# A change to a kernel

A Trainium2 kernel in raw Bass. Each change is traced through the code before it is run; then its result is given, and at the end why.

## The inputs

From the reference program:

~~~python
D_MODEL = 1024
BATCH = 1
SEQ = 256
DEPTH = 2
GRID_W = 64
CTX_LEN = 256
N_MIXERS = 2
N_GDN_LAYERS = (DEPTH + 1) // 2
N_SWA_LAYERS = DEPTH // 2
GDN_HEADS = 8
GDN_DK = D_MODEL // GDN_HEADS
GDN_DV = GDN_DK
GDN_WIDTH = GDN_HEADS * GDN_DK
GDN_CONV = 5
GDN_CHUNK = 64
GDN_IN_WIDTH = 4 * GDN_WIDTH + 4 * GDN_HEADS
SWA_Q_HEADS = 16
SWA_KV_HEADS = 4
SWA_GROUP = SWA_Q_HEADS // SWA_KV_HEADS
SWA_HEAD_DIM = D_MODEL // SWA_Q_HEADS
SWA_Q_WIDTH = SWA_Q_HEADS * SWA_HEAD_DIM
SWA_KV_WIDTH = SWA_KV_HEADS * SWA_HEAD_DIM
WINDOW = 128
ATTN_BLOCK = 128
ROPE_BASE = 10000.0
ROPE_AXIS_DIM = SWA_HEAD_DIM // 2
PEER_HEADS = 8
N_KEYS = 128
N_EXPERTS = N_KEYS * N_KEYS
PEER_TOPK = 16
PEER_D_KEY = 256
PEER_HALF = PEER_D_KEY // 2
PEER_BLOCK = 128
ADA_CHUNKS = 6
RMS_EPS = 1e-6
NEG_INF = -1e30
F32 = jnp.float32
DEPTH_2 = 1
EPS = 1e-6
ROPE_THETA = 10000.0
NEG = -1e30
M_HEADS = 4
M_DQK = 64
M_DV = 128
M_CHUNK = 64
M_CONV = 4
M_QK = M_HEADS * M_DQK
M_V = M_HEADS * M_DV
def setup_inputs(seed=0):
    out = dict(first_inputs(seed))
    for name, value in second_inputs(seed + 1).items():
        if name != "x":
            out[name + "_2"] = value
    return out
def setup_inputs(seed=0):
    import zlib
    import numpy as np
    out = dict(_drawn_inputs(seed))
    spreads = {}
    factors = {'norm1_g': 3.672,
     'gdn_norm_g': 4.63,
     'swa_sinks': 64.0,
     'norm1_w_2': 4.556,
     'm_conv_b_2': 64.0,
     'm_igate_b_2': 64.0,
     'm_out_norm_w_2': 23.82,
     'q_norm_w_2': 8.0,
     'kcmp_norm_w_2': 41.208,
     'kslc_norm_w_2': 22.202,
     'kwin_norm_w_2': 8.0,
     'cmp_k_pe_2': 50.835,
     'cmp_v_pe_2': 36.863,
     'merge_gate_b_2': 22.861,
     'norm2_w_2': 11.156,
     'ffn_conv_b_2': 22.906}
    for name, (base, spread) in spreads.items():
        noise = np.random.default_rng([zlib.crc32(name.encode()), seed]).standard_normal(out[name].shape)
        drawn = base * np.exp(spread * noise) if base else spread * noise
        out[name] = jnp.asarray(drawn.astype(out[name].dtype))
    for name, factor in factors.items():
        out[name] = (out[name] * factor).astype(out[name].dtype)
    return out
~~~

## The kernel

This version passes the check below. Parts that the changes do not touch are left out, as marked.

~~~python
from contextlib import ExitStack
import numpy as np
import concourse.bass as bass
from concourse import mybir
F32 = mybir.dt.float32
F32R = mybir.dt.float32r
U32 = mybir.dt.uint32
BF16 = mybir.dt.bfloat16
ALU = mybir.AluOpType
ACT = mybir.ActivationFunctionType
AX = mybir.AxisListType
MUL, ADD, SUB, MAX = ALU.mult, ALU.add, ALU.subtract, ALU.max
# ... lines 13 to 24 left out
        self.after = {}
# ... lines 26 to 28 left out
    def then_inc(self, signal, event, by=1):
        signal.value += by
        signal.after[event] = signal.value
        if self.ins is not None:
            self.ins.then_inc(signal.handle, by)
# ... lines 34 to 38 left out
    def wait_ge(self, signal, event):
        if not self.real:
            return
        value = signal.after[event]
        if self.past.get(signal, 0) < value:
            self.e.wait_ge(signal.handle, value)
            self.past[signal] = value
# ... lines 46 to 49 left out
class Vec(Queue):
    def tt(self, out, a, b, op):
        return Op(self.e.tensor_tensor(out, a, b, op) if self.real else None)
    def ts(self, out, a, s1, s2, op0, op1=None):
        if not self.real:
            return Op(None)
        if op1 is None:
            return Op(self.e.tensor_scalar(out, a, s1, s2, op0))
        return Op(self.e.tensor_scalar(out, a, s1, s2, op0, op1))
# ... lines 59 to 62 left out
    def cp(self, out, a):
        return Op(self.e.tensor_copy(out, a) if self.real else None)
# ... lines 65 to 85 left out
    def cp(self, out, a, scale=1.0):
        return Op(self.e.activation(out, a, ACT.Copy, scale=scale) if self.real else None)
class Pe(Queue):
    def mm(self, out, l, r, start, stop, skip=False):
        return Op(self.e.matmul(out, l, r, start=start, stop=stop, skip_group_check=skip) if self.real else None)
# ... lines 91 to 93 left out
        self.mm(out, l[0], r[0], start, False, skip=skip)
        self.mm(out, l[0], r[1], False, False, skip=skip)
        return self.mm(out, l[1], r[0], False, stop, skip=skip)
# ... lines 97 to 123 left out
def plan(d):
    out = []
    def add(name, n, lead=(), order=None, whole=False):
        for i in order or range(n):
            src = d[name]
            for j in lead:
                src = src[j]
            out.append(((name, *lead, i), src[i], 1024, whole))
# ... lines 132 to 176 left out
    def alloc(self, stack, name, shape, dt=F32):
        size = 4
        for n in shape[1:]:
            size *= n
        at = self.at
        self.at = (at + size + 31) // 32 * 32
        assert self.at <= self.top, (name, self.at)
        stack.callback(self.back, at)
        if name not in self.made:
            self.made[name] = self.nc.alloc_sbuf_tensor_at(name, list(shape), dt, offset=at)
        return self.made[name]
# ... lines 188 to 215 left out
        bank = [ctx.enter_context(nc.psum_tensor(f"ps{i}", [128, 512], F32)) for i in range(8)]
# ... lines 217 to 220 left out
def issue(nc, d, mem, S, bank, real, ctx):
# ... lines 222 to 226 left out
    alloc = mem.alloc
    def pair(st, name, shape):
        return alloc(st, name + "h", shape, F32R), alloc(st, name + "l", shape, F32R)
    def bc(ap, shape):
        return ap.broadcast_to(shape)
    def v4(ps):
        return ps[:, :].rearrange("p (c t) -> p c t", c=4)
# ... lines 234 to 255 left out
    ident, ones, bones, iota, hot = cc("ident"), cc("ones"), cc("bones"), cc("iota"), cc("hot")
# ... lines 257 to 274 left out
    before, pair_of, pair_before = {}, {}, {}
# ... lines 276 to 278 left out
        before[i] = inside.get(slot(i))
# ... lines 280 to 317 left out
    def lo_to(i, last=None):
        while split["lo"] < min(rank[i] + AHEAD, len(splits)):
            t = splits[split["lo"]]
            if t > i + REACH or last is not None and t > last:
                break
            split["lo"] += 1
            k, w = pair_of[t], stream[t][2]
            e = dve if lo_signal(t) is s_lo_dve else pool
            e.wait_ge(s_hi, t)
            e.tt(lo[:, k, 0:w], slots[slot(t)][:, 0:w], hi[:, k, 0:w].bitcast(F32), SUB).then_inc(lo_signal(t), t)
# ... lines 328 to 362 left out
    def tok_pe(name, n, steps, h, tiles, ps, free):
        c = 0
        for j, w in enumerate(steps):
# ... lines 366 to 370 left out
            for q in range(w):
                ws = (x[0][:, q * n:(q + 1) * n], x[1][:, q * n:(q + 1) * n])
                for tt in tiles:
                    ts = slice(tt * 128, (tt + 1) * 128)
# ... lines 375 to 405 left out
    def norm_apply(name, h, a, z, spans):
        def low(c):
# ... lines 408 to 495 left out
    def gdn_project(qT, kT, vT, zT, decay, gc):
# ... lines 497 to 501 left out
        with ExitStack() as st:
# ... lines 503 to 518 left out
            def tensor():
# ... lines 520 to 530 left out
                def spread(j):
# ... lines 532 to 536 left out
                    pe.mm(bank[6 + j % 2][:, :], bc(ident[0:8, k:k + 1], (8, 128)), inv[j // 8][0:8, :], True,
                          True).then_inc(s_norm, ("spread", j))
# ... lines 539 to 624 left out
            def vector():
# ... lines 626 to 628 left out
                def conv(n):
# ... lines 630 to 634 left out
                    dve.ts(x[:, :, :], p, cw[:, 5 * n + 2:5 * n + 3], None, MUL).then_inc(s_conv, (n, 2))
                    before_ = 2
                    for q in (0, 1, 3, 4):
# ... lines 638 to 641 left out
                        dve.stt(x[:, :, to], p[:, :, of], cw[:, 5 * n + q:5 * n + q + 1], x[:, :, to], MUL,
                                ADD).then_inc(s_conv, (n, q) if q < 4 else n)
# ... lines 644 to 647 left out
                def scale(j):
                    dve.wait_ge(s_norm, ("spread", j))
                    dve.tt(qk[j], qk[j], bank[6 + j % 2][:, :], MUL).then_inc(s_inv, j)
                for n in range(32):
                    lo_to(w_in[n])
                    if n == 1:
                        dve.wait_ge(s_wab, 0)
                        dve.tt(wab[1][:, :, :], raw_ab, wab[0][:, :, :].bitcast(F32), SUB).then_inc(s_gate, "wab")
# ... lines 656 to 660 left out
                    if n == AB + 1:
# ... lines 662 to 664 left out
                        dve.tt(tx[0][:, :, :], ab[:, :, 0:16], bc(sm("dtb").unsqueeze(1), full), ADD).then_inc(s_gate, "biased")
                    if n == AB + 3:
                        dve.wait_ge(s_exp, "ln")
                        dve.stt(tx[0][:, :, :], tx[0][:, :, :], 0.0, tx[2][:, :, :], MAX, ADD).then_inc(s_gate, "softplus")
                        dve.wait_ge(s_gate, "softplus")
                        dve.stt(g[:, :, :], tx[0][:, :, :], -1.0, bc(ea[:, :].unsqueeze(1), full), MUL, MUL).then_inc(s_gate, "g")
                    if n == AB + 6:
# ... lines 672 to 677 left out
                        dve.tt(kd[:, :, :], Gl[:, :, :], Gc[:, :, :], SUB).then_inc(s_gate, "kd")
# ... lines 679 to 697 left out
    def gdn_heads(qT, kT, vT, decay, gc):
        O = vT
        g, beta, Gc, nGc, Gl, cd, eG, bG, kd = decay
        s_mm, s_copy, s_vec, s_mask = S("head_mm"), S("head_copied"), S("head_vec"), S("head_masked")
        with ExitStack() as st:
# ... lines 703 to 718 left out
            def tensor(hd):
# ... lines 720 to 725 left out
                op.then_inc(s_mm, (hd, "kv"))
# ... lines 727 to 730 left out
                op.then_inc(s_mm, (hd, "kk"))
                for dr in range(2):
# ... lines 733 to 736 left out
                    op.then_inc(s_mm, (hd, "decay", dr))
                    yield True
                yield True
                for dr in range(2):
# ... lines 741 to 744 left out
                    op.then_inc(s_mm, (hd, "flip", 0, dr))
                yield True
                for s in range(1, 7):
                    for dr in range(2):
# ... lines 749 to 754 left out
                        op.then_inc(s_mm, (hd, "Y", s, dr))
                    yield True
                    for dr in range(2):
# ... lines 758 to 762 left out
                        op.then_inc(s_mm, (hd, "XT", s, dr))
                    yield True
                    if s < 6:
                        for dr in range(2):
# ... lines 767 to 769 left out
                            op.then_inc(s_mm, (hd, "flip", s, dr))
                        yield True
                for dr in range(2):
# ... lines 773 to 775 left out
                    op.then_inc(s_mm, (hd, "w", dr))
                    yield True
                first = True
                for n in range(4):
                    for dr in range(2):
# ... lines 781 to 790 left out
                        op.then_inc(s_mm, (hd, "vn", n, dr))
                    yield True
                    for dr in range(2):
                        c = order[dr][n]
                        pe.wait_ge(s_copy, (hd, "vn", n, dr))
                        if n < 3:
                            if dr == 1:
                                pe.wait_ge(s_copy, (hd, "vn", n, 0))
                            pe.mm(ps[3 if dr == 0 else 1][:, 0:128], DT[:, dr, c], vn[:, n % 2, dr], True,
                                  True).then_inc(s_mm, (hd, "S", n, dr))
                        op = pe.mm(ps[0][:, cs[c]], vn[:, n % 2, dr], aq[:, dr, c], first, False, skip=True)
                        first = False
                        if n:
                            op = pe.mm(ps[0][:, cs[c]], D[:, :, n - 1][:, dr], qd[:, dr, c], False, False, skip=True)
                        op.then_inc(s_mm, (hd, "o", n, dr))
                    yield True
            def scalar(hd):
                D, DT, LM, X, XT_, bv, aq, qd, kt, vn, ps = parts(hd)
                yield True
                for dr in range(2):
                    col = dr * 8 + hd
                    act.wait_ge(s_vec, (hd, "DT", dr))
                    act.act(qd[:, dr], v4(ps[dr]), ACT.Exp).then_inc(s_copy, (hd, "eG", dr))
# ... lines 814 to 820 left out
                for s in range(1, 7):
                    for dr in range(2):
                        act.wait_ge(s_mm, (hd, "Y", s, dr))
                        if s == 1:
                            act.wait_ge(s_vec, (hd, "aq", dr))
                        act.cp(DT[:, dr], v4(ps[dr])).then_inc(s_copy, (hd, "Y", s, dr))
                    yield True
                    yield True
                    if s < 6:
                        for dr in range(2):
                            act.wait_ge(s_mm, (hd, "flip", s, dr))
                            act.cp(X[:, dr], v4(ps[dr])).then_inc(s_copy, (hd, "X", s, dr))
                        yield True
                for dr in range(2):
                    act.wait_ge(s_mm, (hd, "w", dr))
                    act.cp(X[:, dr], v4(ps[2 + dr]), scale=-1.0).then_inc(s_copy, (hd, "w", dr))
                    yield True
                for n in range(4):
                    for dr in range(2):
                        act.wait_ge(s_mm, (hd, "vn", n, dr))
# ... lines 841 to 843 left out
            def vector(hd):
                D, DT, LM, X, XT_, bv, aq, qd, kt, vn, ps = parts(hd)
                dve.wait_ge(s_mm, (hd, "kv"))
                dve.cp(kt[:, :, :], v4(ps[0])).then_inc(s_vec, (hd, "kt"))
# ... lines 848 to 852 left out
                for dr in range(2):
                    dve.wait_ge(s_mm, (hd, "decay", dr))
                    m1, m2 = ("U", "L") if dr == 0 else ("L", "U")
                    if hd >= 2:
                        dve.wait_ge(s_mm, (hd - 2, "o", 3, 1))
                    dve.tt(D[:, dr], v4(ps[dr]), bc(gk(m1).unsqueeze(1), full), ADD)
                    dve.tt(DT[:, dr], v4(ps[dr]), bc(gk(m2).unsqueeze(1), full), SUB).then_inc(s_vec, (hd, "DT", dr))
# ... lines 860 to 862 left out
                    dve.wait_ge(s_mm, (hd, "kk"))
# ... lines 864 to 866 left out
                    dve.tt(aq[:, dr], v4(ps[3]), DT[:, dr], MUL).then_inc(s_vec, (hd, "aq", dr))
                    dve.tt(qd[:, dr], qd[:, dr], qT[:, hd, :].rearrange("p (c t) -> p c t", c=4), MUL).then_inc(s_vec, (hd, "qd", dr))
                yield True
                for dr in range(2):
                    dve.wait_ge(s_mask, (hd, 0, dr))
                    dve.tt(X[:, dr], bc(ident.unsqueeze(1), full), D[:, dr], SUB).then_inc(s_vec, (hd, "X0", dr))
                    dve.wait_ge(s_mm, (hd, "flip", 0, dr))
                    dve.cp(XT_[:, dr], v4(ps[dr])).then_inc(s_vec, (hd, "XT", 0, dr))
                yield True
                for s in range(1, 7):
                    yield True
                    for dr in range(2):
                        dve.wait_ge(s_mm, (hd, "XT", s, dr))
                        dve.tt(XT_[:, dr], XT_[:, dr], v4(ps[2 + dr]), SUB).then_inc(s_vec, (hd, "XT", s, dr))
# ... lines 881 to 883 left out
                for dr in range(2):
# ... lines 885 to 887 left out
                    dve.tt(LM[:, dr], kt[:, :, :], bc(bG[:, :, col:col + 1], full), MUL).then_inc(s_vec, (hd, "kbg", dr))
                    dve.tt(DT[:, dr], kt[:, :, :], bc(kd[:, :, col:col + 1], full), MUL).then_inc(s_vec, (hd, "kd", dr))
                    yield True
                for n in range(4):
                    yield True
                    if n < 3:
                        for dr in range(2):
# ... lines 895 to 897 left out
                            dve.wait_ge(s_mm, (hd, "S", n, dr))
                            if n == 0:
                                op = dve.cp(D[:, :, n][:, dr], b[:, 0:128])
                            else:
                                dve.wait_ge(s_vec, (hd, "S", n - 1, dr))
                                op = dve.stt(D[:, :, n][:, dr], D[:, :, n - 1][:, dr], cd[:, c, col:col + 1],
                                             b[:, 0:128], MUL, ADD)
                            op.then_inc(s_vec, (hd, "S", n, dr))
                    yield True
                dve.wait_ge(s_mm, (hd, "o", 3, 1))
                dve.cp(O[:, hd, :], ps[0][:, :]).then_inc(s_vec, (hd, "out"))
            def masks(hd):
# ... lines 910 to 913 left out
                for dr in range(2):
                    pool.wait_ge(s_vec, (hd, "LM", dr))
                    pool.tt(D[:, dr], LM[:, dr], bc(gk(f"m{dr}0").unsqueeze(1), full), MUL).then_inc(s_mask, (hd, 0, dr))
                yield True
                for s in range(1, 7):
                    for dr in range(2):
                        if s == 1:
                            pool.wait_ge(s_vec, (hd, "X0", dr))
                        else:
                            pool.wait_ge(s_mm, (hd, "Y", s - 1, dr))
                        pool.tt(D[:, dr], LM[:, dr], bc(gk(f"m{dr}{s}").unsqueeze(1), full), MUL).then_inc(s_mask, (hd, s, dr))
# ... lines 925 to 933 left out
    def gdn_norms(st, name, srcs, scales, then=None, finish=()):
# ... lines 935 to 949 left out
        def tensor():
# ... lines 951 to 957 left out
            for j in range(n):
                if j >= 4:
                    pe.wait_ge(s_inv, (name, j - 4))
                for c in range(4):
                    op = pe.mm(bank[1 + j % 4][:, c * 128:(c + 1) * 128],
                               bc(cols[:, 4 * j + c:4 * j + c + 1], (128, 128)), ident, True, True)
                op.then_inc(s_sum, (name, "spread", j))
        def vector():
            dve.wait_ge(s_sq, (name, "root"))
            dve.rcp(cols[:, :], cols[:, :]).then_inc(s_inv, (name, "inverse"))
            for j, x in enumerate(srcs):
                dve.wait_ge(s_sum, (name, "spread", j))
# ... lines 970 to 978 left out
    def gdn_out(O, zT):
        s_oh, s_ol, s_add = S("gdn_out_hi"), S("gdn_out_lo"), S("gdn_added")
        first = at[("gdn_out", 0)]
        with ExitStack() as st:
            OP = pair(st, "h_o", [128, 8, 512])
            def gated(n):
                dve.wait_ge(S("gdn_norm_inverse"), ("h_n", n))
                dve.stt(O[:, n, :], O[:, n, :], sm("gng")[:, 0:1], zT[:, n, :], MUL, MUL).then_inc(s_ol, ("gated", n))
                if n:
                    low(n - 1)
            def low(n):
                dve.wait_ge(s_oh, n)
                dve.tt(OP[1][:, n, :], O[:, n, :], OP[0][:, n, :].bitcast(F32), SUB).then_inc(s_ol, n)
# ... lines 992 to 995 left out
            gdn_norms(st, "h_n", [O[:, n, :] for n in range(8)], [(0, 8, 1 / 128.0, eps[:, 0:1])], then=gated,
                      finish=(round_, lambda: low(7)))
            g0, g1 = mods(0, 0, 0)[2], mods(0, 0, 1)[2]
            def tensor():
# ... lines 1000 to 1002 left out
                for n in proj_pe([first + n for n in range(8)], OP, 0, 512, lambda n: bank[n % 4], free):
# ... lines 1004 to 1007 left out
            def scalar():
                for n in range(8):
                    hi_to(first + n)
# ... lines 1011 to 1016 left out
            def vector():
                for n in range(8):
                    lo_to(first + n)
                    ps = bank[n % 4]
                    dve.wait_ge(s_used, first + n)
                    dve.stt(XT[:, n, 0:256], ps[:, 0:256], g0[:, n:n + 1], XT[:, n, 0:256], MUL, ADD)
                    dve.stt(XT[:, n, 256:512], ps[:, 256:512], g1[:, n:n + 1], XT[:, n, 256:512], MUL, ADD).then_inc(s_add, n)
# ... lines 1024 to 1026 left out
    def peer(l, a, z, name, then, late=False):
        w = z - a
        nt = w // 128
        halves = [(b, b + 256, mods(l, 1, b // 256)) for b in range(a, z, 256)]
        A = mem.hbm(f"{name}A", (16, 128, 8, w))
        G = mem.hbm(f"{name}G", (w // 32, 128, 128, 32))
        with ExitStack() as st:
            h = pair(st, f"{name}h", [128, 8, w])
# ... lines 1035 to 1040 stand in the diff
            spans = [(b, e, m[0], m[1]) for b, e, m in halves]
            hi_to(at[("wq", l, 0)])
            norm_high(name, h, a, spans)
            norm_inverse(name, w)
# ... lines 1045 to 1051 stand in the diff
        s_gg = [S("gates_loaded0"), S("gates_loaded1")]
        def load(k):
            act.dma(Ag[k % 2][:, :, :], A[k]).then_inc(s_ag[k % 2], (name, k), 16)
# ... lines 1055 to 1065 stand in the diff
        used = [0]
        def scr(n):
            at_ = used[0]
            used[0] += n
            return R[:, at_:at_ + n]
# ... lines 1071 to 1080 stand in the diff
        cand = second[:, 4608:5632].rearrange("p (t c) -> p t c", t=4)
        cr = second[:, 5632:6656].rearrange("p (t c) -> p t c", t=4)
        v = scr(256 * nt).rearrange("p (t n k) -> p t n k", t=nt, n=16)
        ix = scr(256 * nt).rearrange("p (t n k) -> p t n k", t=nt, n=16)
        ixf = scr(256 * nt).rearrange("p (t n k) -> p t n k", t=nt, n=16)
        tv = scr(128 * nt).rearrange("p (t h k) -> p t h k", t=nt, h=8)
        ti = scr(128 * nt).rearrange("p (t h k) -> p t h k", t=nt, h=8)
        ab = scr(128 * nt)
# ... lines 1089 to 1094 stand in the diff
        tiu = ti.bitcast(U32)
        abu = ab.bitcast(U32)
        tvf = tv.rearrange("p t h k -> p (t h) k")
        sf = ssum.rearrange("p t h -> p (t h)")
# ... lines 1099 to 1114 stand in the diff
                pe.wait_ge(s_q, (name, n))
                if n >= 2:
                    pe.wait_ge(s_q, (name, "score", n - 2))
                for tt in range(nt):
                    op = pe.mm(bank[n % 2][:, tt * 128:(tt + 1) * 128], qs[n % 3][:, tt * 128:(tt + 1) * 128],
# ... lines 1120 to 1123 left out
                    pe.wait_ge(s_q, (name, n - 4))
            for n in proj_pe(wq, h, 0, w, lambda n: bank[4 + n % 4], free, normed(name), 3):
                if n == 2:
                    match(0)
                match(n - 1)
# ... lines 1129 to 1138 stand in the diff
                ps = bank[4 + i % 4]
                if i < 4:
                    pe.wait_ge(s_q, (name, 12 + i))
                else:
                    pe.wait_ge(s_gelu, (name, i - 4))
# ... lines 1144 to 1147 left out
                if i == turn_at:
                    pe.wait_ge(s_pick, (name, "gate"))
                    for q, (src, dst) in enumerate(turned):
                        for t in range(nt):
                            op = pe.tr(bank[q][:, t * 128:(t + 1) * 128], src[:, t].rearrange("p h k -> p (h k)"), ident)
                        op.then_inc(s_turn, (name, q))
                for g in behind.get(i, ()):
                    if g == 0:
# ... lines 1156 to 1162 stand in the diff
                    s_q, (name, "score", n))
            def put(g):
                b = g // 8
# ... lines 1166 to 1173 stand in the diff
                    act.wait_ge(s_put, (name, g))
                    act.dma(G[b], stage[b % 2]).then_inc(s_stage[b % 2], (name, b), 16)
            def spill(i):
                act.wait_ge(s_gelu, (name, i))
                act.dma(A[i // 8][:, i % 8, :], ga[i % 3][:, :]).then_inc(s_spill[i % 3], (name, i), 16)
# ... lines 1179 to 1187 left out
            for i in range(128):
                hi_to(u[i])
                if i:
                    spill(i - 1)
                act.wait_ge(s_used, u[i])
# ... lines 1193 to 1202 stand in the diff
                if i == fetch:
                    for b in range(w // 32 - 2, w // 32):
                        act.wait_ge(s_stage[b % 2], (name, b))
                    for j in range(13, 16):
                        act.wait_ge(s_spill[j % 3], (name, j))
# ... lines 1208 to 1215 stand in the diff
                op = dve.max8(val(s, 0), src(s))
            op.then_inc(s_top, (*tag, "max"))
            dve.wait_ge(s_top, (*tag, "max"))
            for s in sets:
                dve.index8(idx(s, 0), val(s, 0), src(s))
# ... lines 1221 to 1231 left out
        def vector():
            for hh in range(8):
                n = 2 * hh
                dve.wait_ge(s_q, (name, "score", n + 1))
                topk((name, "keys", hh), [(t, m) for t in range(nt) for m in range(2)],
                     lambda s, k: v[:, s[0], n + s[1], w8[k]], lambda s, k: ixu[:, s[0], n + s[1], w8[k]],
                     lambda s: Sc[:, s[0], n + s[1], :], lambda s: Sr[:, s[0], s[1], :])
                for t in range(nt):
                    op = dve.tt(cand[:, t].rearrange("p (a b) -> p a b", a=16),
                                bc(v[:, t, n, :].unsqueeze(2), (128, 16, 16)),
                                bc(v[:, t, n + 1, :].unsqueeze(1), (128, 16, 16)), ADD)
                op.then_inc(s_top, (name, "cand", hh))
                dve.wait_ge(s_top, (name, "cand", hh))
                topk((name, "pairs", hh), [(t, hh) for t in range(nt)],
                     lambda s, k: tv[:, s[0], s[1], w8[k]], lambda s, k: tiu[:, s[0], s[1], w8[k]],
                     lambda s: cand[:, s[0], :], lambda s: cr[:, s[0], :])
            dve.cp(top, tv[:, :, :, 0].rearrange("p t h -> p (t h)")).then_inc(s_pick, (name, "top"))
            dve.cp(ixf, ixu).then_inc(s_pick, (name, "ixf"))
            pos = tiu.rearrange("p t h k -> p (t h k)")
            dve.wait_ge(s_pick, (name, "top"))
            dve.tt(tvf, tvf, bc(top.unsqueeze(2), (128, 8 * nt, 16)), SUB).then_inc(s_pick, (name, "shifted"))
            for q, (val, op_) in enumerate(((4, ALU.logical_shift_right), (15, ALU.bitwise_and))):
                dve.wait_ge(s_pick, (name, "ixf") if q == 0 else (name, "part", 0))
                dve.ts(abu, pos, val, None, op_).then_inc(s_pick, (name, "bits", q))
                dve.wait_ge(s_pick, (name, "bits", q))
                dve.cp(ap[q].rearrange("p t h k -> p (t h k)"), abu).then_inc(s_pick, (name, "part", q))
            dve.wait_ge(s_pick, (name, "part", 1))
            i16 = iota[:, 0:16].unsqueeze(1)
            units = [(t, q) for t in range(nt) for q in range(2)]
            def equal(j):
                t, q = units[j]
                if j >= 4:
                    dve.wait_ge(s_pick, (name, "sel", j - 4))
                dve.tt(eqs[j % 4].rearrange("p h k a -> p (h k) a"),
                       bc(ap[q][:, t].rearrange("p h k -> p (h k)").unsqueeze(2), (128, 128, 16)),
                       bc(i16, (128, 128, 16)), ALU.is_equal).then_inc(s_pick, (name, "eq", j))
            def times(j):
                t, q = units[j]
                dve.wait_ge(s_pick, (name, "eq", j))
                dve.tt(eqs[j % 4], eqs[j % 4], bc(ixf[:, t, q:16:2, :].unsqueeze(2), (128, 8, 16, 16)), MUL).then_inc(
                    s_pick, (name, "times", j))
            def add(j):
                t, q = units[j]
                dve.wait_ge(s_pick, (name, "times", j))
                dve.red(sel[q][:, t].rearrange("p h k -> p (h k)"),
                        eqs[j % 4].rearrange("p h k a -> p (h k) a"), ADD).then_inc(s_pick, (name, "sel", j))
            for j in range(2 * nt + 2):
                if j < 2 * nt:
                    equal(j)
                if 1 <= j < 2 * nt + 1:
                    times(j - 1)
                if j >= 2:
                    add(j - 2)
            dve.wait_ge(s_exp, name)
            dve.red(sf, tvf, ADD).then_inc(s_pick, (name, "sum"))
            dve.wait_ge(s_pick, (name, "sum"))
            dve.rcp(sf, sf).then_inc(s_pick, (name, "inverse"))
            dve.wait_ge(s_pick, (name, "inverse"))
            dve.tt(tvf, tvf, bc(sf.unsqueeze(2), (128, 8 * nt, 16)), MUL).then_inc(s_pick, (name, "gate"))
            for i, (src, dst) in enumerate(turned):
# ... lines 1292 to 1308 stand in the diff
            for i in range(128):
                lo_to(u[i], u[127])
        tensor()
        scalar()
        low()
# ... lines 1314 to 1319 stand in the diff
        w = 128 * nt
        per = 512 // w
        v = [at[("v", l, i)] for i in range(128)]
        def acc(m):
            return bank[m // per][:, (m % per) * w:(m % per + 1) * w]
        def tensor():
            for i in range(128):
# ... lines 1327 to 1329 left out
                for m in range(8):
                    if i == 0 and 4 <= m // per:
                        pe.wait_ge(S("expert_gelu"), (name, 120 + m // per))
# ... lines 1333 to 1336 left out
                norm_sum(after, c, 0, w, b_sum)
        def scalar():
            for i in range(128):
                hi_to(v[i])
# ... lines 1341 to 1346 stand in the diff
            for c in range(8):
                norm_square(after, c, 0, w, lambda c: act.wait_ge(s_res, (name, c)))
            norm_root(after, 0, w, b_sum)
        def vector():
            def weigh(i):
                k = i // 8
                if i % 8 == 0:
                    dve.wait_ge(s_ag[k % 2], (name, k))
                    dve.wait_ge(s_gg[k % 2], (name, k))
                x = Ag[k % 2][:, i % 8, :]
                xt = x.rearrange("p (b t) -> p b t", t=32)
                dve.tt(xt, xt, Gg[k % 2][:, :, i % 8, :], MUL).then_inc(s_act, (name, "gated", i))
                if i >= 2:
                    dve.wait_ge(s_used, v[i - 2])
                dve.wait_ge(s_act, (name, "gated", i))
                p = av[i % 2]
# ... lines 1363 to 1370 stand in the diff
                lo_to(v[i])
                if late:
                    late[1](i)
            dve.wait_ge(s_used, v[127])
            for m in range(8):
                for b, e, (_, _, gate) in halves:
                    c = b - halves[0][0]
                    op = dve.stt(XT[:, m, b:e], acc(m)[:, c:c + 256], gate[:, m:m + 1], XT[:, m, b:e], MUL, ADD)
# ... lines 1379 to 1382 left out
    def ada_late(st):
        s_load = [S(f"late_loaded{i}") for i in range(4)]
        s_row, s_silu, s_dot = S("late_cond_loaded"), S("late_cond"), S("late_dot")
        row = alloc(st, "late_row", [128, 2, 1024])
# ... lines 1387 to 1394 left out
        def load(i):
            if i == 0:
                act.dma(row[:, :, :], d["crow"]).then_inc(s_row, 0, 16)
            if i == 4:
                act.wait_ge(s_row, 0)
                act.act(row[:, :, :], row[:, :, :], ACT.Silu).then_inc(s_silu, 0)
# ... lines 1401 to 1405 left out
        def dot(i):
            if i % 2 == 0 and 6 <= i < 118:
# ... lines 1408 to 1411 left out
                for j, col in enumerate(used[k]):
                    if col >= 2:
                        dve.wait_ge(s_dot, col - 2)
                    dve.dot(rest[col % 2], tiles[k % 4][:, :], row[:, j, :], dots[:, col:col + 1]).then_inc(s_dot, col)
            if i == 118:
                dve.wait_ge(s_dot, 79)
                dve.tt(mod[:, 0, 40:48, :], dots[:, 0:16].rearrange("p (m j) -> p m j", j=2),
                       bc(sm("adab0")[:, 40:48].unsqueeze(2), (128, 8, 2)), ADD)
                dve.tt(mod[:, 1, 0:16, :], dots[:, 16:48].rearrange("p (m j) -> p m j", j=2),
                       bc(sm("adab1")[:, 0:16].unsqueeze(2), (128, 16, 2)), ADD)
                dve.tt(mod[:, 1, 16:48, 0], dots[:, 48:80], sm("adab1")[:, 16:48], ADD).then_inc(s_mod, "late")
# ... lines 1423 to 1425 left out
    def swa():
        s_load, s_raw, s_rot, s_sin = S("swa_constants"), S("swa_copied"), S("swa_rotated"), S("swa_swapped")
        s_qk, s_vec, s_exp, s_add = S("swa_mm"), S("swa_vec"), S("swa_act"), S("swa_added")
        first = at[("swa_in", 0)]
        out = at[("swa_out", 0)]
        W = 5
        with ExitStack() as st:
            h = pair(st, "s_h", [128, 8, 512])
            spans = [(0, 256, *mods(1, 0, 0)[0:2]), (256, 512, *mods(1, 0, 1)[0:2])]
            hi_to(first)
            norm_high("s1", h, 0, spans)
            norm_inverse("s1", 512)
            lo_to(first)
            norm_apply("s1", h, 0, 512, spans)
# ... lines 1440 to 1458 left out
            def projected():
# ... lines 1460 to 1469 left out
                for n in proj_pe([first + n for n in range(8)], h, 0, 256, ps_in, free, normed("s1"), 3):
# ... lines 1471 to 1473 left out
                for n in proj_pe([first + 8 + n for n in range(2)], h, 0, 512, lambda n: bank[n], lambda n: pe.wait_ge(s_raw, 4 + n)):
# ... lines 1475 to 1483 left out
            def rotate_act():
                for n in range(8):
                    hi_to(first + n)
                    act.wait_ge(s_used, first + n)
                    act.cp(qr[:, n, :], ps_in(n)[:, 0:256]).then_inc(s_raw, n)
                for n in range(2):
                    hi_to(first + 8 + n)
                    act.wait_ge(s_used, first + 8 + n)
# ... lines 1492 to 1499 left out
            def rotate_dve():
                for n in range(10):
                    lo_to(first + n)
# ... lines 1503 to 1509 left out
                    dve.tt(dst, dst, tmp[:, :], ADD).then_inc(s_rot, n)
                for j in range(2):
                    lo_to(at[("swa_v", j)])
# ... lines 1513 to 1548 left out
            def attend_dve(u):
# ... lines 1550 to 1566 left out
                dve.ts(z[:, 1, :], z[:, 0, :], sm("sinks")[:, hd:hd + 1], -1.0, MAX, MUL).then_inc(s_vec, (u, "-max"))
                yield True
                dve.wait_ge(s_exp, (u, "exp"))
                dve.tt(z[:, 4, :], z[:, 2, :], z[:, 3, :], ADD).then_inc(s_vec, (u, "sum"))
# ... lines 1571 to 1573 left out
                for T in range(2):
                    dve.ts(s[:, T, :], s[:, T, :], z[:, 5, T:T + 1], None, MUL).then_inc(s_vec, (u, "p", T))
# ... lines 1576 to 1578 left out
                dve.tt(oT[1][rows, c, :], bank[6 + u % 2][rows, 0:256], oT[0][rows, c, :].bitcast(F32), SUB).then_inc(s_vec, (u, "out"))
# ... lines 1580 to 1623 left out
            def out_dve():
                for n in range(8):
                    lo_to(out + n)
                    dve.wait_ge(s_used, out + n)
                    dve.stt(XT[:, n, 0:256], ps_in(n)[:, 0:256], g0[:, n:n + 1], XT[:, n, 0:256], MUL, ADD).then_inc(s_add, n)
# ... lines 1629 to 1671 left out
    def hybrid_project(st, h, t, bk):
        s_out, s_conv, s_silu = S("hybrid_copied"), S("hybrid_conv"), S("hybrid_silu")
        s_sq, s_mm, s_vec = S("heads_square"), S("heads_mm"), S("heads_vec")
# ... lines 1675 to 1688 left out
        four = (128, 2, 4)
# ... lines 1690 to 1696 left out
        def tensor():
            def sums(p):
# ... lines 1699 to 1702 left out
                pe.mm(bank[4 + k % 2][:, 0:256], bones, sq[k % 2][:, :], True, True).then_inc(s_mm, (k, "sum"))
            def swap(p):
# ... lines 1705 to 1709 left out
                pe.mm(bank[6 + k % 2][:, 0:256], bk("perm"), xs[k % 2][:, :], True, True).then_inc(s_mm, (k, "swapped"))
# ... lines 1711 to 1718 left out
            def second(q):
# ... lines 1720 to 1754 left out
        def scalar():
# ... lines 1756 to 1764 left out
            def root(k):
                act.wait_ge(s_mm, (k, "sum"))
# ... lines 1767 to 1775 left out
            for p in range(12):
# ... lines 1777 to 1779 left out
                if p < 8:
                    if p in item:
                        if item[p] >= 2:
                            act.wait_ge(s_mm, (item[p] - 2, "sum"))
# ... lines 1784 to 1838 left out
        def vector():
# ... lines 1840 to 1848 left out
            def scale(k, p):
                dve.wait_ge(s_sq, (k, "root"))
                dve.rcp(rs[k % 2][:, :], rs[k % 2][:, :]).then_inc(s_vec, (k, "inverse"))
                if k >= 2:
                    dve.wait_ge(s_mm, (k - 2, "swapped"))
                dve.wait_ge(s_vec, (k, "inverse"))
                dve.stt(xs[k % 2][:, :], place(p), sm(turned[p][1])[:, 0:1], rs[k % 2][:, :], MUL, MUL).then_inc(s_vec, (k, "scaled"))
            def turn(k, p):
                x = place(p)
                dve.wait_ge(s_mm, (k, "swapped"))
# ... lines 1859 to 1861 left out
                dve.tt(x, x, tmp[k % 2][:, :], ADD).then_inc(s_vec, (k, "turned"))
            def conv(n):
# ... lines 1864 to 1867 left out
                dve.ts(a[:, :], p[:, 0:256], cw[:, 4 * n:4 * n + 1], None, MUL).then_inc(s_conv, (n, 0))
# ... lines 1869 to 1914 left out
    def attend(st, h, t, bk, hmp, on):
# ... lines 1916 to 1926 left out
        gate = [at[("w_in2", n)] for n in range(16, 32)]
# ... lines 1928 to 1932 left out
        behind = [[2 * i, 2 * i + 1] if i < 4 else [i + 4] if i < 12 else [] for i in range(steps)]
# ... lines 1934 to 2184 left out
    def merge(t, hmp, on):
# ... lines 2186 to 2188 left out
        with ExitStack() as st:
# ... lines 2190 to 2195 left out
            def tensor():
# ... lines 2197 to 2200 left out
                def row(n):
# ... lines 2202 to 2223 left out
            def vector():
# ... lines 2225 to 2230 left out
                def low(m):
# ... lines 2232 to 2248 left out
    def mlp():
        s_pad, s_conv, s_gelu = S("mlp_padded"), S("mlp_conv"), S("mlp_gelu")
        s_prod, s_high, s_res, s_out = S("mlp_product"), S("mlp_hi"), S("output_added"), S("output_stored")
        up = [at[("ffn_up", (n // 2) + 22 * (n % 2))] for n in range(44)]
        dn = [at[("ffn_dn", n)] for n in range(22)]
        with ExitStack() as st:
# ... lines 2255 to 2299 left out
            def high(n):
                act.wait_ge(s_prod, n)
                act.cp(av[0][:, n, :], pr[n % 3][:, :]).then_inc(s_high, n)
            def vector():
# ... lines 2304 to 2310 left out
                def low(n):
# ... lines 2312 to 2351 left out
def constants():
# ... lines 2353 to 2355 left out
    cst = {"ident": np.eye(128), "ones": np.ones((128, 128)), "bones": (part // 64 == free // 64) * 1.0,
           "iota": np.tile(i, (128, 1)) * 1.0, "hot": np.tile(np.arange(15) == 7, (128, 1)) * 1.0}
# ... lines 2358 to 2474 left out
~~~

## The check

Each version is built for the chip and then run in the instruction-level simulator with its race detector on. The run must end, and the outputs must be finite and agree with the reference within bounds. A version can fail by a data race, a semaphore race, a deadlock, NaN or inf, wrong values, a read of memory that it has not written, or a refusal by the build. The simulator fills memory that was never written with NaN and refuses most reads of bytes that still belong to an earlier tile. The race detector takes semaphore waits and drains, with what follows from them, as order. Queue order serves between TensorE's matmuls and transposes, except in the row-tile case below; on another engine it does not order a compute instruction's write after an earlier compute instruction's read, whatever the distance. It also counts as data races, when nothing orders them, two engines on one PSUM bank and 32-partition quadrant, reads included; two matmuls from different row tiles of one tiling mode into one bank and quadrant; and two Pool instructions in which different Q7 cores both read or both write the same 16 partitions, the cores being counted from each operand's start partition. A wait on an engine's compute instruction covers its earlier compute instructions. Most reads of SBUF or PSUM bytes last written under another tensor's name are refused, padding included.

## Change 1, to the kernel above

~~~diff
--- before.py
+++ after.py
@@ -1035,6 +1035,8 @@
             ga = [alloc(st, f"{name}ga{i}", [128, w]) for i in range(3)]
             av = [pair(st, f"{name}av{i}", [128, w]) for i in range(2)]
             with ExitStack() as s1:
+                one = [alloc(s1, f"{name}one{i}", [128, 4, 3, 128], F32R) for i in range(3)]
+            with ExitStack() as s1:
                 R = alloc(s1, f"{name}R", [128, 14848 + 2064 * nt])
             Ag = [alloc(st, f"{name}Ag{i}", [128, 8, w]) for i in range(2)]
             Gg = [alloc(st, f"{name}Gg{i}", [128, w // 32, 8, 32]) for i in range(2)]
@@ -1045,7 +1047,7 @@
             norm_apply(name, h, a, z, spans)
             act.dma(R[:, 8192:10240], d["keys"][l]).then_inc(S("keys_loaded"), name, 16)
             groups = peer_groups(name, A, G, Ag, Gg)
-            peer_up(l, nt, name, h, A, G, R, ga, groups)
+            peer_up(l, nt, name, h, A, G, R, one, ga, groups)
             peer_down(l, nt, name, Ag, Gg, av, halves, groups, then, ada_late(st) if late else None)
     def peer_groups(name, A, G, Ag, Gg):
         s_ag = [S("act_loaded0"), S("act_loaded1")]
@@ -1055,11 +1057,11 @@
             act.dma(Gg[k % 2][:, :, :, :], G[:, :, 8 * k:8 * k + 8, :].rearrange("b p i t -> p b i t")).then_inc(
                 s_gg[k % 2], (name, k), 16)
         return load
-    def peer_up(l, nt, name, h, A, G, R, ga, groups):
+    def peer_up(l, nt, name, h, A, G, R, one, ga, groups):
         s_keys, s_q, s_score, s_top = S("keys_loaded"), S("query_copied"), S("score_sum"), S("routed")
         s_pick, s_exp, s_turn = S("picked"), S("gate_exp"), S("route_turned")
         s_both, s_mm, s_put = S("gate_columns"), S("gates_product"), S("gates_put")
-        s_gelu, s_iota = S("expert_gelu"), S("iota_copied")
+        s_gelu = S("expert_gelu")
         s_spill = [S(f"act_spilled{i}") for i in range(3)]
         s_stage = [S(f"gates_stored{i}") for i in range(2)]
         w = 128 * nt
@@ -1071,10 +1073,9 @@
         first = scr(8192)
         Sc = first[:, 0:2048 * nt].rearrange("p (t n k) -> p t n k", t=nt, n=16)
         eqs = [first[:, 2048 * i:2048 * i + 2048].rearrange("p (h k a) -> p h k a", h=8, k=16) for i in range(4)]
-        one = [first[:, 1024 * i:1024 * i + 1024].rearrange("p (a t i) -> p a t i", a=2, t=4) for i in range(3)]
         second = scr(6656)
-        stage = [first[:, 4096:8192].rearrange("p (i t) -> p i t", t=32),
-                 second[:, 0:4096].rearrange("p (i t) -> p i t", t=32)]
+        row = [first[:, 4608 + 512 * i:5120 + 512 * i].rearrange("p (t i) -> p t i", t=4) for i in range(2)]
+        stage = [R[:, 5632 + 4096 * i:9728 + 4096 * i].rearrange("p (i t) -> p i t", t=32) for i in range(2)]
         keys = second[:, 0:2048]
         qs = [second[:, 2048 + w * i:2048 + w * i + w] for i in range(3)]
         Sr = second[:, 3584:4608].rearrange("p (t n k) -> p t n k", t=4, n=2)
@@ -1089,6 +1090,8 @@
         ap = [scr(128 * nt).rearrange("p (t h k) -> p t h k", t=nt, h=8) for _ in range(2)]
         sel = [scr(128 * nt).rearrange("p (t h k) -> p t h k", t=nt, h=8) for _ in range(2)]
         I1, I2, GA = scr(w), scr(w), scr(w)
+        GH, GL = (x.rearrange("p t h k -> p (t h k)") for x in ap)
+        GH = GH.bitcast(F32R)
         ssum = scr(8 * nt).rearrange("p (t h) -> p t h", t=nt)
         top = scr(8 * nt)
         ixu = ix.bitcast(U32)
@@ -1099,16 +1102,22 @@
         wq = [at[("wq", l, i)] for i in range(16)]
         u = [at[("u", l, i)] for i in range(128)]
         turned = ((sel[0], I1), (sel[1], I2), (tv, GA))
-        i_ps = bank[3][:, 0:128]
-        turn_at = 56 if nt == 4 else 50
-        many = {i: (3 if nt == 4 else 1) for i in range(turn_at + 2, 128)}
+        turn_at = 36
+        spread = (2, 2, 1) if nt == 4 else (1, 1, 1, 1, 1, 0)
+        many = {i: spread[i % len(spread)] for i in range(turn_at + 2, 128)}
         behind, n_groups = {}, w // 4
         for i in range(turn_at + 2, 128):
             done = sum(len(x) for x in behind.values())
             behind[i] = list(range(done, min(done + many[i], n_groups)))
         last = max(i for i in behind if behind[i])
         assert sum(len(x) for x in behind.values()) == n_groups
-        fetch = min(last + 4, 126)
+        fetch = last + 4
+        assert fetch < 128
+        def half(g, k, a):
+            return bank[2 * (g % 2) + k][:, :].rearrange("p (t a i) -> p t a i", t=2, a=2)[:, :, a]
+        def places(g, k):
+            t = 4 * (g % 8) + 2 * k
+            return stage[g // 8 % 2][:, :, t:t + 2].rearrange("p i t -> p t i")
         def tensor():
             def match(n):
                 pe.wait_ge(s_keys, name)
@@ -1129,10 +1138,11 @@
             match(15)
             def gates(g):
                 pe.wait_ge(s_both, (name, g))
-                if g >= 3:
-                    pe.wait_ge(s_put, (name, g - 3))
+                if g >= 2:
+                    pe.wait_ge(s_put, (name, g - 2))
                 for t in range(4):
-                    op = pe.mm(bank[g % 3][:, t * 128:(t + 1) * 128], one[g % 3][:, 0, t], one[g % 3][:, 1, t], True, True)
+                    b = bank[2 * (g % 2) + t // 2][:, t % 2 * 256:t % 2 * 256 + 256]
+                    op = pe.mm(b, one[g % 3][:, t, 0], one[g % 3][:, t, 1:3].rearrange("p a i -> p (a i)"), True, True)
                 op.then_inc(s_mm, (name, g))
             for i in range(128):
                 x = tile(u[i])
@@ -1156,7 +1166,6 @@
                         pe.wait_ge(s_pick, (name, "turned", 2))
                     gates(g)
         def scalar():
-            act.cp(i_ps, iota).then_inc(s_iota, name)
             def scored(n):
                 act.wait_ge(s_score, (name, n))
                 act.cp(Sc[:, :, n, :], bank[n % 2][:, 0:w].rearrange("p (t k) -> p t k", t=nt)).then_inc(
@@ -1166,8 +1175,9 @@
                 act.wait_ge(s_mm, (name, g))
                 if g % 8 == 0 and b >= 2:
                     act.wait_ge(s_stage[b % 2], (name, b - 2))
-                t = 4 * (g % 8)
-                act.cp(stage[b % 2][:, :, t:t + 4].rearrange("p i t -> p t i"), v4(bank[g % 3])).then_inc(s_put, (name, g))
+                for k in range(2):
+                    op = act.cp(places(g, k), half(g, k, 0))
+                op.then_inc(s_put, (name, "high", g))
             def store(g):
                 if g % 8 == 7:
                     b = g // 8
@@ -1193,10 +1203,10 @@
                 if i >= 3:
                     act.wait_ge(s_spill[i % 3], (name, i - 3))
                 act.act(ga[i % 3][:, :], bank[4 + i % 4][:, 0:w], ACT.Gelu).then_inc(s_gelu, (name, i))
-                if i == 40 // (5 - nt):
+                if i == 32:
                     act.wait_ge(s_pick, (name, "shifted"))
                     act.act(tvf, tvf, ACT.Exp).then_inc(s_exp, name)
-                for g in behind.get(i - 1, ()):
+                for g in behind.get(i - 2, ()):
                     store(g)
                 for g in behind.get(i, ()):
                     put(g)
@@ -1208,8 +1218,6 @@
                     groups(0)
                     groups(1)
             spill(127)
-            for j in range(125, 128):
-                act.wait_ge(s_spill[j % 3], (name, j))
         w8 = (slice(0, 8), slice(8, 16))
         def topk(tag, sets, val, idx, src, rep):
             for s in sets:
@@ -1292,17 +1300,31 @@
                 dve.wait_ge(s_turn, (name, i))
                 dve.cp(dst, bank[i][:, 0:w]).then_inc(s_pick, (name, "turned", i))
             four = (128, 4, 128)
-            dve.wait_ge(s_iota, name)
             dve.wait_ge(s_pick, (name, "turned", 2))
+            dve.cp(GH, GA).then_inc(s_pick, (name, "gate high"))
+            dve.wait_ge(s_pick, (name, "gate high"))
+            dve.tt(GL, GA, GH.bitcast(F32), SUB).then_inc(s_pick, (name, "gate low"))
+            dve.wait_ge(s_pick, (name, "gate low"))
+            def columns_of(x, g):
+                return bc(x[:, 4 * g:4 * g + 4].unsqueeze(2), four)
+            def add(g):
+                dve.wait_ge(s_put, (name, "high", g))
+                for k in range(2):
+                    x = places(g, k)
+                    op = dve.tt(x, half(g, k, 1), x, ADD)
+                op.then_inc(s_put, (name, g))
             for g in range(w // 4):
                 o = one[g % 3]
+                dve.tt(row[g % 2], bc(iota.unsqueeze(1), four), columns_of(I1, g), ALU.is_equal).then_inc(s_pick, (name, "row", g))
                 if g >= 3:
                     dve.wait_ge(s_mm, (name, g - 3))
-                dve.tt(o[:, 0], bc(i_ps.unsqueeze(1), four), bc(I2[:, 4 * g:4 * g + 4].unsqueeze(2), four), ALU.is_equal)
-                for t in range(4):
-                    n = 4 * g + t
-                    op = dve.ts(o[:, 1, t], iota, I1[:, n:n + 1], GA[:, n:n + 1], ALU.is_equal, MUL)
-                op.then_inc(s_both, (name, g))
+                dve.tt(o[:, :, 0], bc(iota.unsqueeze(1), four), columns_of(I2, g), ALU.is_equal)
+                dve.wait_ge(s_pick, (name, "row", g))
+                dve.tt(o[:, :, 1], row[g % 2], columns_of(GH.bitcast(F32), g), MUL)
+                dve.tt(o[:, :, 2], row[g % 2], columns_of(GL, g), MUL).then_inc(s_both, (name, g))
+                if g >= 1:
+                    add(g - 1)
+            add(w // 4 - 1)
         def low():
             for n in range(16):
                 lo_to(wq[n])
@@ -1314,6 +1336,7 @@
         vector()
     def peer_down(l, nt, name, Ag, Gg, av, halves, groups, then, late):
         s_act, s_res = S("expert_act"), S("expert_added")
+        s_spill = [S(f"act_spilled{i}") for i in range(3)]
         after, b_sum = then
         s_ag = [S("act_loaded0"), S("act_loaded1")]
         s_gg = [S("gates_loaded0"), S("gates_loaded1")]
@@ -1341,6 +1364,9 @@
                 if late:
                     late[0](i)
                 k = i // 8
+                if i == 1:
+                    for j in range(125, 128):
+                        act.wait_ge(s_spill[j % 3], (name, j))
                 if i % 8 == 1 and 1 <= k < 15:
                     act.wait_ge(s_act, (name, "gated", 8 * k - 1))
                     groups(k + 1)
@@ -1363,8 +1389,9 @@
                 dve.cp(p[0][:, :], x).then_inc(s_act, (name, "hi", i))
                 dve.wait_ge(s_act, (name, "hi", i))
                 dve.tt(p[1][:, :], x, p[0][:, :].bitcast(F32), SUB).then_inc(s_act, (name, i))
+            lo_to(v[0], v[0])
+            weigh(0)
             lo_to(v[0])
-            weigh(0)
             for i in range(128):
                 if i < 127:
                     weigh(i + 1)
~~~

### Trace

1. The diff, hunk by hunk.
   - `peer`: `one` becomes three F32R tensors `[128, 4, 3, 128]`, in a stack that closes before `R` is allocated.
   - Call and signature: `one` is passed in, and `s_iota` is dropped.
   - Views: `row` and `stage` are new cuts of `R`; `GH` and `GL` lie over `ap`.
   - Schedule: `turn_at = 36`, new `spread`, `fetch = last + 4`, new `half` and `places`.
   - `gates`: two banks per group, a 256-column moving operand, a wait at distance 2.
   - ACT: `put` increments `s_put` with `(name, "high", g)`; exp and `store` move, and the tail spill waits go.
   - DVE: gate split, new columns, and `add(g)`, which increments `s_put` with `(name, g)`.
   - `peer_down`: spill waits at `i == 1`, and `lo_to(v[0], v[0])` before `weigh(0)`.

2. Space. One `one` tensor takes 4*3*128*4 = 6144 bytes, so three take 18432 bytes, or 4608 floats. `R` starts at the same address, so `one` covers `R[0:4608]` and adds nothing to the total. `row` is `R[4608:5632]`, and `stage` is `R[5632:9728]` and `R[9728:13824]`; these do not meet.

3. Does a read cross tensor names? `R[0:4608]` held `Sc` and parts of `eqs`, all consumed before the gate columns. DVE writes every third of `one` under its own name before `s_both`, and PE reads it under that name. `places` for g%8 = 0..7, k = 0,1 cover t = 0..31, so each `stage` is filled under `R`. Closed.

4. `GH` and `GL` overwrite `ap[0]` and `ap[1]`. The copy into `GH` waits for `"turned", 2`, a later `s_pick` value than every `equal` read, and the subtract waits for `"gate high"`. `GH` is written as F32R, so it is rounded; the row mask is 0 or 1, so the products keep its value. Legal for DVE and SBUF.

5. Matmul shapes. For t = 3, g = 1 the output is `bank[3][:, 256:512]`, the stationary operand is 128 by 128 and the moving operand 128 by 256. The Trainium skill's PSUM page limits an output to one 2 KiB bank; 1 KiB fits. `half(1, 1, a)` picks the matching columns. Closed.

6. Schedule, nt = 4. 38%3 = 2, so i = 38 gets group 0. i = 39 gets groups 1 and 2. From 39, each three steps take five groups: 126 groups stand after i = 113, and i = 114 takes the last two. `last = 114` and `fetch = 118`. For nt = 2 the 64 groups also end at i = 114. Both asserts hold.

7. At `fetch`, ACT waits for both last stage stores. Each store followed `s_put`, which was meant to follow DVE's last add, and `put` waited for PE. If the events mean what they say, overwriting `R` and `one` with `Ag` and `Gg` is ordered. That condition needs the signal arithmetic.

8. How is an event turned into a number? `then_inc` does `signal.value += by` and `signal.after[event] = signal.value`; `wait_ge` emits `wait_ge(signal.handle, value)`. The number is the running total in the order of the Python calls, with no engine in it. One semaphore therefore has meaningful values only where its increments occur in that order, or where a wait needs all that can have landed by then.

9. Who increments `s_put`? Before the change, only ACT in `put`. Now `op.then_inc(s_put, (name, "high", g))` is on ACT and `op.then_inc(s_put, (name, g))` is on DVE. The calls at the end run `tensor()`, `scalar()`, `low()`, `vector()`, so all of `scalar` is counted before any of `vector`. With base B and N = 128:
   - `("high", g)` = B + g + 1, that is B+1 to B+128;
   - `(name, g)` = B + 129 + g, that is B+129 to B+256.
   
   At run time the two engines interleave.

10. First trips.
   - i = 38: PE issues `gates(0)`. ACT `put(0)` raises `s_put` to B+1.
   - DVE at loop g = 1 runs `add(0)`: it needs B+1, which only high 0 can supply. It raises the count to B+2.
   - DVE at loop g = 2 builds its columns (no `s_mm` wait, as g < 3), then `add(1)` waits for B+2.
   
   That value is meant to be high 0 and high 1, but high 0 plus `add(0)` gives the same count. Does another wait force high 1 before `add(1)`? In the loop over g, apart from `add(0)`'s, DVE's waits before it are on its own `s_pick`. ACT's `put(1)` comes at i = 39, after that step's gelu, and waits only for `s_mm` 1. Nothing orders it with `add(0)`. The wait can be met by different sets of increments.

11. Consequence in data. If `add(0)` fills the count, `add(1)` reads banks 2 and 3 and `places(1, k)` while PE or ACT may still be working on group 1. That would be an unordered access and a bank conflict as well, caused by the same signal.

12. Consequence in progress. `gates(2)` at i = 39 waits for `(name, 0)` = B+129. By then ACT can have given high 0 and high 1, since `put(2)` needs `s_mm` 2. DVE's loop g = 5 waits for `s_mm` 2, so DVE gives at most adds 0 to 3. The count reaches B+6 at most, so PE would stop for ever. This is certain, but it is reached only after DVE has passed the ambiguous wait.

13. Could the left-out lines of the signal class separate engines? The printed `then_inc` and `wait_ge` use one `value`, one `handle` and one `after`; elsewhere the code picks `lo_signal(t)` by engine, which fits a semaphore per engine.

14. Remaining places. The spill waits moved to `i == 1` of `peer_down` precede `groups(2)`; `groups(0)` and `groups(1)` need only spills 0 to 15, waited for through 13 to 15 at `fetch`. PE's reuse of banks 0 to 3 in `peer_down` depends on `av`, which DVE writes after its adds. `lo_to(v[0], v[0])` only leaves the splits of `v[1]` and `v[2]` to after `weigh(0)`.

15. Weighing. Space, shapes and names hold. The fault is `s_put` shared by ACT and DVE with values numbered as if all ACT increments came first. The ambiguous wait at `add(1)` is met earliest and does not depend on a particular schedule for a detector that follows order; the PE stall at B+129 follows it, and the data conflict of step 11 is a symptom. The forecast is a semaphore race, with deadlock as the nearest alternative if the stall is reported first.

Verdict before the run: it fails with a semaphore race (chance of passing: 4 in 100).

### Result

The version failed with a data race.

~~~text
PsumBankConflict: PSUM bank conflict (core 0): DVE READ(ps2) and the earlier PE WRITE(ps2) both use PSUM bank 2, partitions 0-31, and nothing orders them: the earlier instruction is PE instruction #4338 and engine DVE is only synchronized with PE instructions through #4312.
Prior Instruction I-8048 :  PE Matmult out=[dt.float32@ps2_set+256:[[512, 128], [1, 256]]] in=[dt.float32r@paone1_121_set+512:[[1536, 128], [1, 256]], dt.float32r@paone1_121_set+384:[[1536, 128], [1, 128]]] start_tensor_calc=True stop_tensor_calc=True tile_size=(128, 128) tile_position=(0, 0) 
Current Instruction I-13489 : DVE TensorTensor wait:S[gates_put]>=2 out=[dt.float32@paR_123_set+5636:[[23104, 128], [1, 2], [32, 128]]] in=[dt.float32@ps2_set+128:[[512, 128], [256, 2], [1, 128]], dt.float32@paR_123_set+5636:[[23104, 128], [1, 2], [32, 128]]] op=AluOpType.add 
~~~

## Trying a fix

Steps 9 to 11 found this fault. The wait `S[gates_put]>=2` is `add(1)`: R offset 5636 is `places(1, 0)`, ps2+128 is `half(1, 0, 1)`. High 0 plus `add(0)` meets it, so nothing covers PE #4338, group 1's matmul into ps2+256. ACT's increments need their own semaphore.

~~~diff
--- before.py
+++ after.py
@@ -1062,5 +1062,5 @@
         s_pick, s_exp, s_turn = S("picked"), S("gate_exp"), S("route_turned")
         s_both, s_mm, s_put = S("gate_columns"), S("gates_product"), S("gates_put")
-        s_gelu = S("expert_gelu")
+        s_gelu, s_put_high = S("expert_gelu"), S("gates_put_high")
         s_spill = [S(f"act_spilled{i}") for i in range(3)]
         s_stage = [S(f"gates_stored{i}") for i in range(2)]
@@ -1178,5 +1178,5 @@
                 for k in range(2):
                     op = act.cp(places(g, k), half(g, k, 0))
-                op.then_inc(s_put, (name, "high", g))
+                op.then_inc(s_put_high, (name, g))
             def store(g):
                 if g % 8 == 7:
@@ -1309,5 +1309,5 @@
                 return bc(x[:, 4 * g:4 * g + 4].unsqueeze(2), four)
             def add(g):
-                dve.wait_ge(s_put, (name, "high", g))
+                dve.wait_ge(s_put_high, (name, g))
                 for k in range(2):
                     x = places(g, k)
~~~

Each semaphore now has one incrementing engine. High g follows `s_mm` g, so `add(g)` is ordered after PE and ACT on group g; `gates(g)` and `store(g)` count DVE's adds alone, which removes the stall of step 12 too. The new semaphore replaces `s_iota`, so their number should not grow. Rewriting `row` at g follows `add(g - 2)`, which waits past its reads. The overlays of `R` and the moved waits stay unproved behind the first fault; that is the remaining risk. Chance of passing: 84 in 100.

The patched version passed the check.

The run bears out the cause: with `s_put_high` raised by ACT alone, the version passed. It cures the fault. Every split add and the three-buffer `one` stay, and no overlap between different groups is given up; `add(g)` keeps only the wait for its own group that the change meant. No other printed place needs this mending. The overlays, the schedule and the moved spill waits passed together, none tested alone, and the patched version was not run on a chip.

## Why change 1 failed

The deciding rules are the kernel's own numbering, by running total in trace order, and the check's rule on two engines in one PSUM bank and quadrant. Before the change ACT alone raised `s_put`, and DVE read no group's product from PSUM; its reads of banks 0 to 2 were of the turned columns, before the groups.

A chip could be harmed by this access: the Trainium skill's PSUM page says a TensorE write overlapping a VectorE read of one bank and quadrant raises `PSUM_COLLISION` and mostly returns wrong data.

The trace in hindsight. Steps 8 to 11 reach the cause and even the access that was reported. Step 15 goes wrong in its forecast: the data conflict is indeed a symptom of the shared count, but the step ranks the ambiguous wait above it, assuming without a check that the wait would be reported before the access it let through. Step 10 had shown `add(1)` passing with nothing linking it to PE's group 1, and step 11 had named banks 2 and 3. The check counts two engines on one PSUM bank and quadrant as a data race, so a data race could be forecast from those lines.

The stall in step 12 recounts correctly, but its last clause is false: `gates(2)` first waits for `s_both` 2, which DVE raises before `add(1)`, so PE can reach its endless wait before DVE has passed the ambiguous one. Step 15 repeats that clause where it says that the stall "follows" the ambiguous wait. The stall was not reported, since the conflict came first. The patched version does not have it: there `gates(2)` needs `s_put` 1, which `add(0)` supplies. Step 13's remark on a semaphore per engine matches the repair.

To carry over. When a change makes a second engine increment a semaphore whose values are numbered in trace order, recount each wait for the real interleaving. Then follow the wrongly passed wait to its first unordered access, which may be what the checker reports.
